# A change to a kernel

A Trainium2 kernel in raw Bass. Each change is traced through the code before it is run; then its result is given, and at the end why.

## The inputs

From the reference program:

~~~python
D_MODEL = 1024
BATCH = 1
SEQ = 256
DEPTH = 2
GRID_W = 64
CTX_LEN = 256
EPS = 1e-6
FOURIER_GROUPS = 4
FOURIER_GW = D_MODEL // 16
FOURIER_W = FOURIER_GROUPS * FOURIER_GW
CONV_W = D_MODEL // 4
CONV_K = 31
POOL_WINDOWS = (2, 4, 8, 16)
POOL_GW = D_MODEL // 16
POOL_W = len(POOL_WINDOWS) * POOL_GW
HEAD_DIM = 64
N_HEADS = D_MODEL // 128
N_KV_HEADS = N_HEADS // 4
Q_PER_KV = N_HEADS // N_KV_HEADS
Q_W = N_HEADS * HEAD_DIM
KV_W = N_KV_HEADS * HEAD_DIM
ROPE_THETA = 10000.0
Q_BLOCK = 128
N_BRANCH = 4
OFF_F = 0
OFF_C = OFF_F + FOURIER_W
OFF_P = OFF_C + 2 * CONV_W
OFF_Q = OFF_P + POOL_W
OFF_K = OFF_Q + Q_W
OFF_V = OFF_K + KV_W
OFF_G = OFF_V + KV_W
IN_W = OFF_G + N_BRANCH * D_MODEL
D_FF = ((8 * D_MODEL // 3 + 127) // 128) * 128
N_EXPERTS = 8
TOP_K = 2
D_FF_EXPERT = 7 * D_MODEL // 2
N_DENSE = (DEPTH + 1) // 2
N_MOE = DEPTH // 2
kernel_name = 'hybrid_parallel_fnet_conformer_pool_gqa_moe_dit'
_drawn_inputs = setup_inputs
def setup_inputs(seed: int = 0) -> dict:
    key = jax.random.key(seed)
    ks = jax.random.split(key, 28)
    L, D = DEPTH, D_MODEL
    return {
        'x': _normal(ks[0], (BATCH, SEQ, D), 1.0),
        'c': _normal(ks[1], (BATCH, D), 1.0),
        'ctx': _normal(ks[2], (BATCH, CTX_LEN, D), 1.0),
        'c_ctx': _normal(ks[3], (D,), 1.0),
        'w_mod': _normal(ks[4], (L, D, 6 * D), D ** -0.5),
        'b_mod': _normal(ks[5], (L, 6 * D), 0.02),
        'norm1_g': 1.0 + _normal(ks[6], (L, D), 0.02),
        'norm2_g': 1.0 + _normal(ks[7], (L, D), 0.02),
        'w_in': _normal(ks[8], (L, D, IN_W), D ** -0.5),
        'w_br_fourier': _normal(ks[9], (L, FOURIER_W, D), FOURIER_W ** -0.5),
        'conv_dw': _normal(ks[10], (L, CONV_K, CONV_W), CONV_K ** -0.5),
        'conv_b': _normal(ks[11], (L, CONV_W), 0.02),
        'conv_norm_g': 1.0 + _normal(ks[12], (L, CONV_W), 0.02),
        'w_br_conv': _normal(ks[13], (L, CONV_W, D), CONV_W ** -0.5),
        'pool_w': _normal(ks[14], (L, len(POOL_WINDOWS), POOL_GW, POOL_GW), POOL_GW ** -0.5),
        'pool_scale': 1.0 + _normal(ks[15], (L, POOL_W), 0.02),
        'w_br_pool': _normal(ks[16], (L, POOL_W, D), POOL_W ** -0.5),
        'q_norm_g': 1.0 + _normal(ks[17], (L, HEAD_DIM), 0.02),
        'k_norm_g': 1.0 + _normal(ks[18], (L, HEAD_DIM), 0.02),
        'w_br_attn': _normal(ks[19], (L, Q_W, D), Q_W ** -0.5),
        'w_out': _normal(ks[20], (L, D, D), D ** -0.5),
        'ffn_w1': _normal(ks[21], (N_DENSE, D, D_FF), D ** -0.5),
        'ffn_w3': _normal(ks[22], (N_DENSE, D, D_FF), D ** -0.5),
        'ffn_w2': _normal(ks[23], (N_DENSE, D_FF, D), D_FF ** -0.5),
        'moe_router': _normal(ks[24], (N_MOE, D, N_EXPERTS), D ** -0.5),
        'moe_w1': _normal(ks[25], (N_MOE, N_EXPERTS, D, D_FF_EXPERT), D ** -0.5),
        'moe_w3': _normal(ks[26], (N_MOE, N_EXPERTS, D, D_FF_EXPERT), D ** -0.5),
        'moe_w2': _normal(ks[27], (N_MOE, N_EXPERTS, D_FF_EXPERT, D), D_FF_EXPERT ** -0.5),
    }
def setup_inputs(seed=0):
    import zlib
    import numpy as np
    out = dict(_drawn_inputs(seed))
    spreads = {}
    factors = {'norm1_g': 3.011,
     'conv_b': 4.17,
     'conv_norm_g': 4.052,
     'q_norm_g': 5.44,
     'k_norm_g': 3.236,
     'norm2_g': 2.821}
    for name, (base, spread) in spreads.items():
        noise = np.random.default_rng([zlib.crc32(name.encode()), seed]).standard_normal(out[name].shape)
        drawn = base * np.exp(spread * noise) if base else spread * noise
        out[name] = jnp.asarray(drawn.astype(out[name].dtype))
    for name, factor in factors.items():
        out[name] = (out[name] * factor).astype(out[name].dtype)
    return out
~~~

## The kernel

This version passes the check below. Parts that the changes do not touch are left out, as marked.

~~~python
from contextlib import ExitStack
import numpy as np
import concourse.bass as bass
from concourse import mybir
F32 = mybir.dt.float32
F32R = mybir.dt.float32r
I32 = mybir.dt.int32
ALU = mybir.AluOpType
ACT = mybir.ActivationFunctionType
AX = mybir.AxisListType.X
P = 128
DEPTH, D, LAT, CTX = 2, 1024, 256, 256
T = LAT + CTX
KD = D // P
# ... lines 15 to 25 left out
BRANCH_ORDER = (0, 2, 3, 1)
BRANCH_K = (2, 2, 2, 4)
BLOCK_KV, BLOCK_Q, BLOCK_FC, BLOCK_GP, BLOCK_BRANCH, BLOCK_OUT, N_BLOCKS = 0, 1, 3, 5, 7, 23, 27
BLOCK_LEN = [KD * 256] * BLOCK_BRANCH + [(KD + BRANCH_K[i]) * 256 for i in BRANCH_ORDER for _ in range(4)] \
    + [KD * 256] * 4
SLOT_LEN = max(BLOCK_LEN)
# ... lines 32 to 37 stand in the diff
MOE_UNROLL = 4
MOE_TURNS = FE_TILES // MOE_UNROLL
CHUNK = 3 * D
BEFORE = {"ffn_y_free": 1, "scatter_free": 1, "moe_up_full": 2, "moe_down_full": 4, "moe_split": 4, "sums_read": 1}
COLS = {}
_at = 0
for _name, _n in (("b_mod", 48), ("norm1", 8), ("norm2", 8), ("conv_b", 2), ("conv_g", 2), ("pool_scale", 2),
# ... lines 45 to 47 left out
VEC_LEN = _at
CONST = {}
_at = 0
for _name, _n in (("ones", P), ("eps", 1), ("ident", P), ("heads", P), ("rot", P), ("dup0", P), ("dup1", P), ("chan_cos", P),
# ... lines 52 to 55 left out
CONST_LEN = _at
# ... lines 57 to 61 left out
def psum_order(layer):
    streams = range(2 - layer)
    order = ["norm1", "k", "v"] + [f"q{t}" for t in range(4)]
# ... lines 65 to 86 left out
TILES = [("k", BLOCK_KV, 0), ("v", BLOCK_KV, 1)] + [(f"q{t}", BLOCK_Q + t // 2, t % 2) for t in range(4)] \
# ... lines 88 to 90 left out
H_BEFORE = {(0, "norm1"): 0, (0, "norm2"): 2 * KD, (1, "norm1"): 4 * KD, (1, "norm2"): 6 * KD}
# ... lines 92 to 94 left out
def build(nc, xT_in, consts_in, pool_in, vec_in, cond_in, rows_in, router_in, first_in, mod_in, attn_in, ffn13_in, ffn2_in, moe_in, out):
    with ExitStack() as ctx:
        def sb(name, shape, dt=F32):
            return ctx.enter_context(nc.sbuf_tensor(name, shape, dt))
        sems = {}
        def S(name):
            if name not in sems:
                sems[name] = ctx.enter_context(nc.semaphore(name))
            return sems[name]
# ... lines 104 to 107 left out
        def at(name, shape, off=None, dt=F32, parts=P):
            n = int(np.prod(shape))
            if off is None:
                off = top[0]
                top[0] += (n + 7) // 8 * 8
            assert off + n <= room - 32, (name, off + n, room)
            return nc.alloc_sbuf_tensor_at(name, [parts, *shape], dt, offset=base + 4 * off)
        xT = at("xT", [KD, T])
        const = at("const", [CONST_LEN])
        vec = at("vec", [DEPTH, VEC_LEN])
        cond = at("cond", [2 * KD])
        cs = at("cs", [2 * KD])
        router = at("router", [KD, E])
        modT = at("modT", [DEPTH, 48, 2])
# ... lines 122 to 129 left out
        W = at("W", [MOE_UNROLL * CHUNK])
        slots = [W[:, s * SLOT_LEN:(s + 1) * SLOT_LEN] for s in range(RING)]
        f13 = [W[:, a:a + 2048].rearrange("p (m k f) -> p m k f", m=2, k=KD) for a in (0, 2048)]
        f2 = W[:, 4096:6144].rearrange("p (s d) -> p s d", s=2)
        mring = W[:, RING * SLOT_LEN:RING * SLOT_LEN + MOD_RING * D].rearrange("p (r k) -> p r k", r=MOD_RING)
        csb = [W[:, RING * SLOT_LEN + MOD_RING * D:], at("csb_ctx", [D])[:, :]]
# ... lines 136 to 139 left out
        junk = nc.alloc_sbuf_tensor_at("mod_junk", [P, D], mybir.dt.bfloat16, offset=base + 4 * rstd_at)
# ... lines 141 to 144 left out
        wh = at("tile_high", [TILE_RING, KD, P], dt=F32R)
        wl = at("tile_low", [TILE_RING, KD, P], dt=F32R)
        region = top[0]
        merged = at("merged", [KD, T])
        hsq = at("hsq", [5, T], region)
        Yf = at("Yf", [4, 2, 2 * P], region)
        Zp = at("Zp", [4, 2, P], region + 4 * T)
        pT = at("pT", [2, 4, 4, P], region)
# ... lines 153 to 165 left out
        fT = at("fT", [2, T])
        plT = at("plT", [2, T])
        attnT_at = top[0]
        attnT = at("attnT", [4, T])
        Xf = at("Xf", [2, T], attnT_at)
        Xp = at("Xp", [2, T], attnT_at + 2 * T)
# ... lines 172 to 180 stand in the diff
        f2l = at("f2_low", [2, D], dt=F32R)
        fsil = at("fsil", [2, T])
        fprod = at("fprod", [2, T])
        fah = at("fact_high", [2, T], dt=F32R)
        fal = at("fact_low", [2, T], dt=F32R)
        top[0] = shared
        Pm = at("Pm", [2, (E + 1) * SLOTS])
        PwT = at("PwT", [E * LAT])
        htok = at("htok", [2, D])
        ysum = at("ysum", [D])
# ... lines 191 to 199 left out
        m2h = at("m2_high", [4, D], dt=F32R)
        m2l = at("m2_low", [4, D], dt=F32R)
        Pw = at("Pw", [2, E, SLOTS])
        hT = at("hT", [KD, LAT], split_at + 3 * 4096)
        banks = [ctx.enter_context(nc.psum_tensor(f"bank{b}", [P, 512], F32)) for b in range(8)]
        def C(name):
            a, b = CONST[name]
            return const[:, a:b]
        def V(layer, name):
            a, b = COLS[name]
            return vec[:, layer, a:b]
        seq = C("seq").rearrange("p (c t) -> p c t", c=2)
        use = {}
        for layer in range(DEPTH):
            for name in psum_order(layer):
                use[layer, name] = (len(use) % 8, len(use) // 8)
        uses_to = [len(psum_order(0)), len(use)]
        def filled(eng, layer, name):
            b, k = use[layer, name]
            eng.wait_ge(S(f"bank_full{b}"), k + 1)
            return banks[b]
        def free(layer, name):
            return S(f"bank_free{use[layer, name][0]}")
        def read(eng, layer, name):
            eng.wait_ge(free(layer, name), use[layer, name][1] + 1)
# ... lines 225 to 230 left out
        def block_at(layer, idx):
            n = layer * N_BLOCKS + idx
            return n % RING, n // RING
        def raw_tile(layer, idx, col):
            w = slots[block_at(layer, idx)[0]][:, 0:KD * 256].rearrange("p (k n) -> p k n", k=KD)
            return w[:, :, col * P:(col + 1) * P]
        blk = ctx.enter_context(nc.Block())
        @blk.sync
        def _(sp):
            sp.dma_start(crow[:, :], rows_in).then_inc(S("rows_in"), 16)
# ... lines 241 to 253 stand in the diff
                for idx in range(N_BLOCKS):
                    s, _ = block_at(layer, idx)
                    n = BLOCK_LEN[idx]
                    last = idx - RING
                    if last >= BLOCK_OUT:
                        filled(sp, layer, f"out{2 * (last - BLOCK_OUT) + 1}")
                    elif last >= BLOCK_BRANCH:
                        b, part = divmod(last - BLOCK_BRANCH, 4)
                        filled(sp, layer, f"branch{BRANCH_ORDER[b]}{2 * part + 1}")
# ... lines 263 to 269 stand in the diff
                    if idx == BLOCK_GP:
                        filled(sp, layer, "k")
                        for c in range(2):
                            sp.dma_start(poolm[c][:, :, :], pool_in[:, c]).then_inc(S("poolm_in"), 16)
                if layer == 0:
                    filled(sp, layer, "out3")
                    sp.dma_start(f13[0], ffn13_in[0, 0].rearrange("p (m k f) -> p m k f", m=2, k=KD)) \
                        .then_inc(S("ffn13_in0"), 16)
                    filled(sp, layer, "out5")
                    sp.dma_start(f13[1], ffn13_in[0, 1].rearrange("p (m k f) -> p m k f", m=2, k=KD)) \
                        .then_inc(S("ffn13_in1"), 16)
                    sp.dma_start(f2, ffn2_in[0].rearrange("p (s d) -> p s d", s=2)).then_inc(S("ffn2_in"), 16)
                    with sp.Fori(1, F_TILES // 2) as i:
                        for s in range(2):
                            sp.wait_ge(S("ffn_low_ready"), 3 * i + (s - 2))
                            sp.dma_start(f13[s], ffn13_in[i, s].rearrange("p (m k f) -> p m k f", m=2, k=KD)) \
                                .then_inc(S(f"ffn13_in{s}"), 16)
                        sp.wait_ge(S("ffn_low_ready"), 3 * i)
                        sp.dma_start(f2, ffn2_in[i].rearrange("p (s d) -> p s d", s=2)).then_inc(S("ffn2_in"), 16)
                filled(sp, layer, "out7")
            def chunks(n):
                with sp.Fori(0, E * MOE_TURNS) as it:
                    for u in range(MOE_UNROLL):
                        m = it * MOE_UNROLL + (n * E * FE_TILES + u + 1)
                        slot = (u + 1) % MOE_UNROLL
                        sp.wait_ge(S("moe_split"), m + 1)
                        sp.dma_start(chunk[slot], moe_in[it * MOE_UNROLL + (u + 1)]).then_inc(S(f"chunk_in{slot}"), 16)
            sp.dma_start(chunk[0], moe_in[0]).then_inc(S("chunk_in0"), 16)
            chunks(0)
            sp.wait_ge(S("over_ready"), 1)
            over = sp.value_load(over_i[0:1, 0:1], min_val=0, max_val=LAT)
            sp.wait_ge(S("scatter_free"), 1 + 4 * E)
            with sp.If(over > SLOTS):
                chunks(1)
                sp.wait_ge(S("scatter_free"), 1 + 8 * E)
            sp.dma_start(out, xT[:, :, 0:LAT]).then_inc(S("out_done"), 16)
# ... lines 306 to 312 stand in the diff
                    pool.wait_ge(S("mod_tile_used"), n - MOD_RING + 1)
                pool.dma_start(mring[:, r], mod_in[n]).then_inc(S(f"mod_in{r}"), 16)
        @blk.tensor
        def _(pe):
            nxt = Next(pe)
            mm = pe.matmul
            def opened(layer, name):
                b, k = use[layer, name]
                if k:
                    pe.wait_ge(S(f"bank_free{b}"), k)
                return banks[b]
            def done(layer, name, ins):
                ins.then_inc(S(f"bank_full{use[layer, name][0]}"), 1)
            def block_ready(layer, idx):
                s, k = block_at(layer, idx)
                pe.wait_ge(S(f"block_in{s}"), 16 * (k + 1))
                return slots[s][:, 0:KD * 256].rearrange("p (k n) -> p k n", k=KD)
            def sum_squares(layer, name, n):
                ni = NORMS.index((layer, name))
                b = opened(layer, name)
                pe.wait_ge(S("square_used"), (ni + 1) * (KD - 1))
                mm(b[:, 0:n], C("ones"), root[:, 0:n], start=True, stop=False)
                pe.wait_ge(S("square_ready"), (ni + 1) * KD)
                done(layer, name, mm(b[:, 0:n], C("ones"), nsq[:, 1, 0:n], start=False, stop=True))
            def modulation():
                pe.wait_ge(S("rows_in"), 16)
                for s in range(2):
                    for hf in range(2):
                        mm(banks[2 * s + hf][:, :], crow[:, D + s * P:D + (s + 1) * P], crow[:, hf * 512:(hf + 1) * 512],
# ... lines 342 to 357 stand in the diff
                read(pe, layer, "dup1")
                def scores(u):
                    s, g, qt, j = units[u]
                    h = 4 * g + j
                    half = slice(64 * (h % 2), 64 * (h % 2) + 64)
                    a, z = (0, T) if s == 0 else (LAT, T)
                    q0 = s * LAT + qt * P
                    b = opened(layer, f"S{u}")
                    done(layer, f"S{u}", mm(b[:, 0:z - a], qk[half, 1 + h // 2, q0:q0 + P], kdup[half, g, a:z],
                                            start=True, stop=True))
                def turned(u):
# ... lines 369 to 371 left out
                    for c in range(4 - 2 * s):
                        last = pe.transpose(b[:, c * P:(c + 1) * P], prob[:, u % 3, c * P:(c + 1) * P], C("ident"))
                    done(layer, f"T{u}", last)
                def values(v):
# ... lines 376 to 384 left out
                    done(layer, f"V{v}", last)
# ... lines 386 to 392 left out
            def attention_half(layer):
                N = T if layer == 0 else LAT
                streams = range(2 - layer)
                last_stream = 1 - layer
                if layer:
                    sum_squares(layer, "norm1", T)
                def project(name, n=N):
                    t = layer * len(TILES) + TILE_NO[name]
                    r = t % TILE_RING
# ... lines 402 to 407 left out
                    done(layer, name, last)
# ... lines 409 to 411 left out
                for k in range(KD):
                    pe.wait_ge(S("h_ready"), H_BEFORE[layer, "norm1"] + 2 * (k + 1))
                    for (t, b), name in zip(pair, ("k", "v")):
                        r = t % TILE_RING
# ... lines 416 to 418 left out
                        if k == KD - 1:
                            done(layer, name, last)
# ... lines 421 to 423 left out
                for t in range(5):
# ... lines 425 to 427 left out
                    done(layer, f"heads{t}", mm(b[:, 0:n], C("heads"), hsq[:, t, 0:n], start=True, stop=True))
# ... lines 429 to 432 left out
                for c in range(4):
                    last = pe.transpose(b[:, c * P:(c + 1) * P], vch[:, c * P:(c + 1) * P], C("ident"))
                done(layer, "vtok", last)
                for t in range(5):
                    nxt("head_normed")
                    b = opened(layer, f"rot{t}")
                    done(layer, f"rot{t}", mm(b[:, 0:LAT], C("rot"), qk[:, t, 0:LAT], start=True, stop=True))
                both = const[:, CONST["chan_cos"][0]:CONST["chan_sin"][1]]
# ... lines 441 to 479 left out
                for bi, i in enumerate(BRANCH_ORDER):
# ... lines 481 to 487 left out
                    for j in range(KD):
                        hf, jj = divmod(j, 2)
                        s, k = block_at(layer, BLOCK_BRANCH + 4 * bi + hf)
                        pe.wait_ge(S(f"block_in{s}"), 16 * (k + 1))
# ... lines 492 to 577 left out
            mm(banks[5][:, 2 * E:3 * E], C("ones"), m[:, 1, :], start=False, stop=True).then_inc(S("rank_full"), 1)
# ... lines 579 to 586 left out
            def experts(n):
# ... lines 588 to 611 left out
                def expert(e, first=False):
# ... lines 613 to 621 left out
                    def turned(m, u):
                        pe.wait_ge(S("moe_product"), m + 1)
                        pe.transpose(banks[2 + u % 2][:, 0:SLOTS], mprod[:, u % 2, :], C("ident")).then_inc(S("moe_turned"), 1)
# ... lines 625 to 639 left out
                    if not first:
# ... lines 641 to 646 left out
                    if first:
# ... lines 648 to 658 left out
                    if first:
# ... lines 660 to 665 left out
                expert(0, first=True)
# ... lines 667 to 678 left out
        def _(act):
# ... lines 680 to 682 left out
            fn(cs[:, :], cond[:, :], ACT.Silu).then_inc(S("cs_ready"), 1)
            act.wait_ge(S("cs_ready"), 1)
            def modulation():
                for s in range(2):
                    for hf in range(2):
                        act.wait_ge(S("cond_spread"), 2 * s + hf + 1)
                        fn(csb[s][:, hf * 512:(hf + 1) * 512], banks[2 * s + hf][:, :], ACT.Silu).then_inc(S("cs_row_ready"), 1)
                act.wait_ge(S("const_early_in"), 16)
                act.wait_ge(S("x_in"), 16)
                squares(0, "norm1", T)
# ... lines 693 to 695 left out
            def squares(layer, name, n):
                for k in range(KD):
# ... lines 698 to 701 left out
                    if k == KD - 1:
                        fn(spare[:, :], C("eps"), ACT.Sqrt)
# ... lines 704 to 707 left out
                    if k >= 2:
                        nxt("square_used")
                    fn(nsq[:, k % 2, 0:n], xT[:, k, 0:n], ACT.Square).then_inc(S("square_ready"), 1)
                nxt("square_used")
            def norm(layer, name, n):
                if layer or name == "norm2":
# ... lines 714 to 719 stand in the diff
                        nxt("h_scaled")
                        bias = modT[:, layer, shift + k, s:s + 1]
                        if layer and name == "norm2":
                            fn(hT[:, k, :], hT[:, k, :], ACT.Identity, bias=bias).then_inc(S("h_ready"), 1)
                        else:
                            fn(hh[:, k, s * LAT:(s + 1) * LAT], ht[:, (2 * k + s) % 4, :], ACT.Identity, bias=bias) \
                                .then_inc(S("h_high_ready"), 1)
            def split(layer, n):
                if n >= len(TILES):
                    return
                _, idx, col = TILES[n]
                s, use0 = block_at(layer, idx)
                act.wait_ge(S(f"block_in{s}"), 16 * (use0 + 1))
                if n >= TILE_RING:
                    filled(act, layer, TILES[n - TILE_RING][0])
# ... lines 735 to 743 stand in the diff
                        n = T if t == 0 else N
                        b = filled(act, layer, name)
                        fn(hsq[:, t, 0:n], b[:, 0:n], ACT.Square).then_inc(S("head_square_ready"), 1)
                        fn(qk[:, t, 0:n], b[:, 0:n], ACT.Copy).then_inc(free(layer, name), 1)
                    split(layer, TILE_NO[name] + TILE_RING)
                for t in range(5):
                    n = T if t == 0 else N
                    b = filled(act, layer, f"heads{t}")
                    fn(hsq[:, t, 0:n], b[:, 0:n], ACT.Sqrt, bias=C("eps"), scale=1.0 / HD) \
                        .then_inc(free(layer, f"heads{t}"), 1)
                for c in range(2):
                    b = filled(act, layer, f"cg{c}")
                    fn(sg[:, c, 0:N], b[:, 0:N], ACT.Sigmoid).then_inc(free(layer, f"cg{c}"), 1)
                    split(layer, TILE_NO[f"cg{c}"] + TILE_RING)
                for c in range(2):
                    split(layer, TILE_NO[f"P{c}"] + TILE_RING)
# ... lines 760 to 769 left out
                for u in range(len(units) + LAG):
                    if u >= LAG:
                        keep_turned(u - LAG)
                    if u < len(units):
# ... lines 774 to 776 left out
                        fn(prob[:, u % 3, 0:n], b[:, 0:n], ACT.Exp, bias=stat[:, u % 4, 0:1], scale=HD ** -0.5,
                           accum_out=stat[:, u % 4, 1:2]).then_inc(free(layer, f"S{u}"), 1)
                step = 0
                for i in BRANCH_ORDER:
                    if i == 1:
# ... lines 782 to 785 left out
                        fn(root[:, 0:N], b[:, 0:N], ACT.Sqrt, bias=C("eps"), scale=1.0 / 256) \
# ... lines 787 to 790 left out
                    for j in range(KD):
# ... lines 792 to 798 left out
                        split(layer, TILE_NO[f"gate{i}{j}"] + TILE_RING)
# ... lines 800 to 803 left out
            def turn(i, last):
# ... lines 805 to 807 left out
                for s in range(2):
                    act.wait_ge(S("ffn_up1_full"), i * 2 + (s + 1))
                    fn(fsil[:, s, :], banks[2 * s][:, :], ACT.Silu).then_inc(S("ffn_silu_ready"), 1)
# ... lines 811 to 820 left out
            for r in range(4):
                act.wait_ge(S("htok_full"), r + 1)
                hf, t = divmod(r, 2)
                fn(htok[:, t, hf * 512:(hf + 1) * 512], banks[1 + r][:, :], ACT.Copy).then_inc(S("htok_ready"), 1)
            act.wait_ge(S("gap_ready"), 1)
            fn(R[:, ODDS, 0, 0:2], R[:, GAP, 0, 0:2], ACT.Exp).then_inc(S("odds_ready"), 1)
            def chunk_high(m, u, turn):
                act.wait_ge(S(f"chunk_in{u}"), turn * 16 + 16)
                act.wait_ge(S("moe_up_full"), m + 1)
                fn(m13h[:, u % 2], chunk[u][:, 0:2 * D].rearrange("p (k n) -> p k n", k=KD), ACT.Copy).then_inc(S("moe_up_high"), 1)
                act.wait_ge(S("moe_down_full"), m + 1)
                fn(m2h[:, u, :], chunk[u][:, 2 * D:CHUNK], ACT.Copy).then_inc(S("moe_down_high"), 1)
            def gathered_high(count):
                for hf in range(2):
                    act.wait_ge(S("gather_full"), count + (hf + 1))
                    fn(hgh[:, 4 * hf:4 * hf + 4, :], banks[6 + hf][:, :].rearrange("p (k s) -> p k s", k=4), ACT.Copy) \
                        .then_inc(S("gathered_high"), 1)
            def experts(n):
                def keep_weighted(half):
                    for r in range(2 * half, 2 * half + 2):
                        act.wait_ge(S("turned_full"), n * 4 + r + 1)
                        fn(PwT[:, r * 512:(r + 1) * 512], banks[6 + r % 2][:, :], ACT.Copy).then_inc(S("turned_read"), 1)
# ... lines 843 to 845 left out
                def sums(e):
                    act.wait_ge(S("moe_down_full"), e * FE_TILES + (n * E * FE_TILES + FE_TILES + 4))
                    fn(ysum[:, 0:512], banks[4][:, :], ACT.Copy)
                    fn(ysum[:, 512:D], banks[5][:, :], ACT.Copy).then_inc(S("sums_read"), 1)
                def expert(e, first=False):
                    m0 = e * FE_TILES + n * E * FE_TILES
                    turn0 = e * MOE_TURNS + n * E * MOE_TURNS
                    def silu(m, u):
                        act.wait_ge(S("moe_up_full"), m + 3)
                        fn(msil[:, u % 2, :], banks[u % 2][:, 0:P], ACT.Silu).then_inc(S("moe_silu"), 1)
                    def act_high(m, u):
                        act.wait_ge(S("moe_turned"), m + 1)
                        fn(mah[:, u % 2, :], banks[2 + u % 2][:, 0:SLOTS], ACT.Copy).then_inc(S("moe_act_high"), 1)
                    for u in range(MOE_UNROLL):
                        chunk_high(m0 + (u + 1), (u + 1) % 4, turn0 + (u + 1) // 4)
                        if u == 1 and not first:
# ... lines 862 to 865 left out
                        if u == 3 and first:
# ... lines 867 to 876 left out
                expert(0, first=True)
# ... lines 878 to 886 left out
        def _(dve):
            nxt = Next(dve)
            own = [0]
            tt, ts, stt = dve.tensor_tensor, dve.tensor_scalar, dve.scalar_tensor_tensor
# ... lines 891 to 897 left out
            def add_square(layer, name, k, n):
                if k < 1:
                    return
                ni = NORMS.index((layer, name))
                dve.wait_ge(S("square_ready"), ni * KD + k + 1)
                if k > 1:
                    dve.wait_ge(S("square_used"), ni * (KD - 1) + k)
                tt(root[:, 0:n], nsq[:, 0, 0:n] if k == 1 else root[:, 0:n], nsq[:, k % 2, 0:n], ALU.add) \
                    .then_inc(S("square_used"), 2 if k == 1 else 1)
            def spread(tile, s, start, out_):
                return dve.tensor_tensor_reduce(out=junk[:, :] if s else tile, in0=tile, in1=csb[s], scale=1.0,
                                                scalar=start, op0=ALU.mult, op1=ALU.add, accum_out=out_)
            def mod_tile(n):
                r = n % MOD_RING
                layer, col = (0, MOD_FIRST + n) if n < MOD_LATER else (1, 6 * KD - MOD_EXTRA + n - MOD_LATER)
                dve.wait_ge(S(f"mod_in{r}"), 16 * (n // MOD_RING + 1))
                if layer == 0:
                    if n:
                        dve.wait_ge(S("mod_tile_used"), n)
                    spread(mring[:, r], 1, vec[:, 0, col:col + 1], modT[:, 0, col, 1:2])
                spread(mring[:, r], 0, vec[:, layer, col:col + 1], modT[:, layer, col, 0:1]).then_inc(S("mod_tile_used"), 1)
# ... lines 919 to 939 stand in the diff
                gain = V(layer, name).unsqueeze(2).broadcast_to([P, KD, ns])
                a = (1 + 3 * n) * KD
                step(stt(out=scale[:, n, :, 0:ns], in0=modT[:, layer, a:a + KD, 0:ns], scalar=1.0, in1=gain,
                         op0=ALU.add, op1=ALU.mult))
            def slice_low(s, turn):
                dve.wait_ge(S("ffn_high_ready"), 3 * turn + (s + 1))
                tt(f13s[s][1][:], f13[s], f13s[s][0][:].bitcast(F32), ALU.subtract).then_inc(S("ffn_low_ready"), 1)
# ... lines 947 to 952 stand in the diff
                def low(s, k):
                    nxt("h_high_ready")
                    a = slice(s * LAT, (s + 1) * LAT)
                    stt(out=hl[:, k, a], in0=ht[:, (2 * k + s) % 4, :], scalar=modT[:, layer, shift + k, s:s + 1],
                        in1=hh[:, k, a].bitcast(F32), op0=ALU.add, op1=ALU.subtract).then_inc(S("h_ready"), 1)
                for m, (s, k) in enumerate(units):
# ... lines 959 to 962 left out
                    stt(out=hT[:, k, :] if whole else ht[:, (2 * k + s) % 4, :], in0=xT[:, k, s * LAT:(s + 1) * LAT],
# ... lines 964 to 968 left out
            def split(layer, n):
                if n >= len(TILES):
                    return
                _, idx, col = TILES[n]
                nxt("tile_high_ready")
                r = (layer * len(TILES) + n) % TILE_RING
                tt(wl[:, r], raw_tile(layer, idx, col), wh[:, r].bitcast(F32), ALU.subtract).then_inc(S("tile_low_ready"), 1)
            def attention_half(layer):
# ... lines 977 to 985 stand in the diff
                        b = filled(dve, layer, name)
                        dve.tensor_copy(vch[:, :], b[:, :]).then_inc(free(layer, name), 1)
                    elif name[0] == "F":
                        b = filled(dve, layer, name)
                        dve.tensor_copy(Xf[:, int(name[1]), 0:N], b[:, 0:N]).then_inc(free(layer, name), 1)
                    elif name[0] == "c":
# ... lines 992 to 994 left out
                    split(layer, TILE_NO[name] + TILE_RING)
# ... lines 996 to 1003 left out
                for c in range(2):
# ... lines 1005 to 1007 left out
                    tt(y, y, sg[:, c, 0:N].rearrange("p (s t) -> p s t", t=LAT), ALU.mult).then_inc(S("conv_gated"), 1)
                    split(layer, TILE_NO[f"cg{c}"] + TILE_RING)
                for c in range(2):
                    b = filled(dve, layer, f"P{c}")
                    dve.tensor_copy(Xp[:, c, 0:N], b[:, 0:N]).then_inc(free(layer, f"P{c}"), 1)
                    split(layer, TILE_NO[f"P{c}"] + TILE_RING)
# ... lines 1014 to 1017 left out
                cos = C("cos").unsqueeze(1).broadcast_to([P, 5, LAT])
                step(tt(hsq[:, :, 0:LAT], qk[:, :, 0:LAT], cos, ALU.mult))
                for t in range(5):
                    b = filled(dve, layer, f"rot{t}")
                    tt(hsq[:, t, LAT:T], b[:, 0:LAT], C("sin"), ALU.mult).then_inc(free(layer, f"rot{t}"), 1)
                for t in range(5):
                    read(dve, layer, f"rot{t}")
                tt(qk[:, :, 0:LAT], hsq[:, :, 0:LAT], hsq[:, :, LAT:T], ALU.add).then_inc(S("roped"), 1)
# ... lines 1026 to 1075 left out
                def tap(k, c):
# ... lines 1077 to 1079 left out
                    if k == 0:
                        step(ts(dst, src, w, V(layer, "conv_b")[:, c:c + 1], ALU.mult, ALU.add), lag=1)
                    else:
                        step(stt(out=dst, in0=src, scalar=w, in1=dst, op0=ALU.mult, op1=ALU.add), lag=1)
                taps = [(k, c) for k in range(CONV_K) for c in range(2)]
                for bi, i in enumerate(BRANCH_ORDER):
# ... lines 1086 to 1093 left out
                    for j in range(KD):
# ... lines 1095 to 1097 left out
                        if bi == 0:
                            tt(merged[:, j, 0:N], sg[:, n % 2, 0:N], b[:, 0:N], ALU.mult).then_inc(free(layer, f"branch{i}{j}"), 1)
                        else:
                            tt(sq[:, n % 2, 0:N], sg[:, n % 2, 0:N], b[:, 0:N], ALU.mult).then_inc(free(layer, f"branch{i}{j}"), 1)
                            read(dve, layer, f"branch{i}{j}")
                            add = tt(merged[:, j, 0:N], merged[:, j, 0:N], sq[:, n % 2, 0:N], ALU.add)
                            if bi == 3:
                                add.then_inc(S("merged_ready"), 1)
                            else:
                                step(add)
                        split(layer, TILE_NO[f"gate{i}{j}"] + TILE_RING)
# ... lines 1109 to 1118 left out
                if layer == 0:
                    dve.wait_ge(S("mod_tile_used"), MOD_LATER)
                    gains(0, "norm2")
                for j in range(KD):
                    add_square(layer, "norm2", j - 1, N)
# ... lines 1124 to 1126 left out
                        mod_tile(MOD_LATER + j - 1)
                    b = filled(dve, layer, f"out{j}")
                    for s in range(ns):
                        x = xT[:, j, s * LAT:(s + 1) * LAT]
                        last = stt(out=x, in0=b[:, s * LAT:(s + 1) * LAT], scalar=modT[:, layer, 2 * KD + j, s:s + 1], in1=x,
                                   op0=ALU.mult, op1=ALU.add)
# ... lines 1133 to 1139 stand in the diff
                for q in range(2):
                    dve.wait_ge(S(f"mod_in{q}"), (2 * i + pair) * 16 + 16 * ((MOD_LATER + MOD_EXTRA) // MOD_RING + 1))
                    if pair == 0:
                        dve.wait_ge(S("mod_tile_used"), i * 4 + (MOD_LATER + MOD_EXTRA + q))
                        spread(mring[:, q], 1, 0.0, msum[:, 0, q, 1:2])
                    spread(mring[:, q], 0, 0.0, msum[:, pair, q, 0:1]).then_inc(S("mod_tile_used"), 1)
# ... lines 1146 to 1148 left out
                bias = vec[:, 1, bass.ds(a, 2)].unsqueeze(2).broadcast_to([P, 2, ns])
                tt(modT[:, 1, bass.ds(a, 2), 0:ns], msum[:, pair, :, 0:ns], bias, ALU.add).then_inc(S("mod_pair_kept"), 1)
            def turn(i, last):
                dve.wait_ge(S("ffn_high_ready"), 3 * i + 3)
                tt(f2l[:, :, :], f2, f2h[:, :, :].bitcast(F32), ALU.subtract).then_inc(S("ffn_low_ready"), 1)
                for s in range(2):
# ... lines 1155 to 1157 left out
                    tt(fprod[:, s, :], fsil[:, s, :], banks[2 * s + 1][:, :], ALU.mult).then_inc(S("ffn_product_ready"), 1)
                    dve.wait_ge(S("ffn_act_high_ready"), i * 2 + (s + 1))
                    tt(fal[:, s, :], fprod[:, s, :], fah[:, s, :].bitcast(F32), ALU.subtract).then_inc(S("ffn_act_ready"), 1)
# ... lines 1161 to 1163 left out
                for d in range(KD):
                    if last:
                        add_square(1, "norm1", d - 1, T)
                    dve.wait_ge(S("ffn_y_full"), i * KD + (d + 1))
                    for s in range(2):
                        x = xT[:, d, s * LAT:(s + 1) * LAT]
                        last_ins = stt(out=x, in0=banks[4 + d % 4][:, s * LAT:(s + 1) * LAT],
                                       scalar=modT[:, 0, 5 * KD + d, s:s + 1], in1=x, op0=ALU.mult, op1=ALU.add)
# ... lines 1172 to 1179 left out
            gains(1, "norm1")
            gains(1, "norm2")
            attention_half(1)
            dve.wait_ge(S("logits_full"), 1)
            for t in range(2):
                step(dve.tensor_copy(R[:, LOGITS, t], banks[6 * t][:, 0:E]))
            iota8 = C("iota8")
# ... lines 1187 to 1195 left out
            step(stt(out=R[:, REST], in0=R[:, FIRST], scalar=-3.0e38, in1=R[:, LOGITS], op0=ALU.mult, op1=ALU.add))
            choose(REST, SECOND, 2)
            tt(R[:, MASK], R[:, FIRST], R[:, SECOND], ALU.add).then_inc(S("mask_ready"), 1)
            dve.wait_ge(S("mask_ready"), 1)
            tt(R[:, GAP, 0, 0:2], top[:, 2:4], top[:, 0:2], ALU.subtract).then_inc(S("gap_ready"), 1)
            dve.wait_ge(S("rank_full"), 1)
            step(ts(R[:, EQUAL], R[:, MASK], -1.0, 1000.0, ALU.add, ALU.mult))
            step(tt(R[:, RANK], banks[5][:, 0:2 * E].rearrange("p (t e) -> p t e", t=2), R[:, MASK], ALU.mult))
            step(tt(R[:, RANK], R[:, RANK], R[:, EQUAL], ALU.add))
            def weights():
                dve.wait_ge(S("odds_ready"), 1)
                odds, w = R[:, ODDS, 0, 0:2], R[:, WEIGHT, 0]
                step(ts(R[:, GAP, 0, 2:4], odds, 1.0, None, ALU.add))
                step(dve.reciprocal(w[:, 0:2], R[:, GAP, 0, 2:4]))
                step(tt(w[:, 2:4], w[:, 0:2], odds, ALU.mult))
                for t in range(2):
                    step(ts(R[:, FIRST, t], R[:, FIRST, t], w[:, t:t + 1], None, ALU.mult))
                    step(stt(out=R[:, COMB, t], in0=R[:, SECOND, t], scalar=w[:, 2 + t:3 + t], in1=R[:, FIRST, t],
                             op0=ALU.mult, op1=ALU.add))
            step(dve.tensor_reduce(over_f[:, :], banks[5][:, 2 * E:3 * E], AX, ALU.max))
            dve.tensor_copy(over_i[:, :], over_f[0:1, :]).then_inc(S("over_ready"), 1)
            def chunk_low(m, u):
                dve.wait_ge(S("moe_up_high"), m + 1)
                tt(m13l[:, u % 2], chunk[u][:, 0:2 * D].rearrange("p (k n) -> p k n", k=KD), m13h[:, u % 2].bitcast(F32),
                   ALU.subtract).then_inc(S("moe_up_low"), 1)
                dve.wait_ge(S("moe_down_high"), m + 1)
                tt(m2l[:, u, :], chunk[u][:, 2 * D:CHUNK], m2h[:, u, :].bitcast(F32), ALU.subtract).then_inc(S("moe_split"), 1)
# ... lines 1223 to 1228 left out
            def experts(n):
# ... lines 1230 to 1259 left out
                def expert(e, first=False):
                    m0 = e * FE_TILES + n * E * FE_TILES
                    def product(m, u):
                        dve.wait_ge(S("moe_silu"), m + 1)
                        tt(mprod[:, u % 2, :], msil[:, u % 2, :], banks[u % 2][:, P:2 * P], ALU.mult).then_inc(S("moe_product"), 1)
# ... lines 1265 to 1295 left out
def constants():
# ... lines 1297 to 1301 left out
    put("ones", np.ones((P, P)))
# ... lines 1303 to 1322 left out
    s = np.concatenate([np.cos(t), np.sin(t)], axis=1).reshape(2, P, 512)
# ... lines 1324 to 1341 left out
def tiled(w, width):
    k, n = w.shape
    return w.reshape(k // P, P, n // width, width).transpose(2, 1, 0, 3).reshape(n // width, P, k // P * width)
def columns(v):
    return np.ascontiguousarray(v.reshape(-1, P).T)
def layout(a):
    a = {k: np.asarray(v) for k, v in a.items()}
    x = np.concatenate([a["x"][0], a["ctx"][0]], axis=0)
    vec = np.zeros((P, DEPTH, VEC_LEN), np.float32)
    attn = np.zeros((DEPTH, N_BLOCKS, P, SLOT_LEN), np.float32)
    for l in range(DEPTH):
        def put(name, v):
            vec[:, l, COLS[name][0]:COLS[name][1]] = v
        put("b_mod", columns(a["b_mod"][l]))
        put("norm1", columns(a["norm1_g"][l]))
# ... lines 1357 to 1371 left out
        attn[l, BLOCK_KV, :, 0:KD * 256] = tiled(w[:, off_k:off_g], 256)[0]
        attn[l, BLOCK_Q:BLOCK_FC, :, 0:KD * 256] = tiled(w[:, off_q:off_k], 256)
        attn[l, BLOCK_FC:BLOCK_BRANCH, :, 0:KD * 256] = tiled(w[:, 0:1024], 256)
        branch = [a["w_br_fourier"][l], a["w_br_conv"][l], a["w_br_pool"][l], a["w_br_attn"][l]]
        for b, i in enumerate(BRANCH_ORDER):
            at = BLOCK_BRANCH + 4 * b
            attn[l, at:at + 4, :, 0:KD * 256] = tiled(w[:, off_g + i * D:off_g + (i + 1) * D], 256)
            attn[l, at:at + 4, :, KD * 256:(KD + BRANCH_K[i]) * 256] = tiled(branch[i], 256)
        attn[l, BLOCK_OUT:, :, 0:KD * 256] = tiled(a["w_out"][l], 256)
    consts, pool = constants()
# ... lines 1382 to 1388 stand in the diff
    turns = F_TILES // 2
    ffn13 = np.stack([tiled(f1, P), tiled(f3, P)], axis=2).reshape(turns, 2, P, 2 * D)
    ffn2 = f2.reshape(turns, 2, P, D).transpose(0, 2, 1, 3).reshape(turns, P, 2 * D)
    moe = np.empty((E * FE_TILES + 1, P, CHUNK), np.float32)
    for e in range(E):
        rows = moe[e * FE_TILES:(e + 1) * FE_TILES]
        up = rows[:, :, 0:2 * D].reshape(FE_TILES, P, KD, 2, P)
        up[:, :, :, 0] = tiled(a["moe_w1"][0, e], P).reshape(FE_TILES, P, KD, P)
        up[:, :, :, 1] = tiled(a["moe_w3"][0, e], P).reshape(FE_TILES, P, KD, P)
        rows[:, :, 0:2 * D] = up.reshape(FE_TILES, P, 2 * D)
        rows[:, :, 2 * D:] = a["moe_w2"][0, e].reshape(FE_TILES, P, D)
    moe[-1] = moe[0]
    return {
        "xT": np.ascontiguousarray(x.T.reshape(KD, P, T).transpose(1, 0, 2)),
        "consts": consts,
        "pool_windows": pool,
        "vectors": vec,
# ... lines 1406 to 1408 left out
        "w_mod_first": first,
# ... lines 1410 to 1415 left out
def kernel(**inputs):
# ... lines 1417 to 1424 left out
    return np.ascontiguousarray(got.transpose(2, 1, 0).reshape(1, LAT, D))
~~~

## The check

Each version is built for the chip and then run in the instruction-level simulator with its race detector on. The run must end, and the outputs must be finite and agree with the reference within bounds. A version can fail by a data race, a semaphore race, a deadlock, NaN or inf, wrong values, a read of memory that it has not written, or a refusal by the build. The simulator fills memory that was never written with NaN and refuses most reads of bytes that still belong to an earlier tile. The race detector takes semaphore waits and drains, with what follows from them, as order. Queue order serves between TensorE's matmuls and transposes, except in the row-tile case below; on another engine it does not order a compute instruction's write after an earlier compute instruction's read, whatever the distance. It also counts as data races, when nothing orders them, two engines on one PSUM bank and 32-partition quadrant, reads included; two matmuls from different row tiles of one tiling mode into one bank and quadrant; and two Pool instructions in which different Q7 cores both read or both write the same 16 partitions, the cores being counted from each operand's start partition. A wait on an engine's compute instruction covers its earlier compute instructions. Most reads of SBUF or PSUM bytes last written under another tensor's name are refused, padding included.

## Change 1, to the kernel above

~~~diff
--- before.py
+++ after.py
@@ -32,6 +32,8 @@
 RING = 3
 TILE_RING = 3
 MOD_FIRST = 2 * KD
+MOD_ROWS = 5
+MOD_COLS = MOD_FIRST - MOD_ROWS
 MOD_LATER = 6 * KD - MOD_FIRST
 MOD_EXTRA = 4
 MOD_RING = 2
@@ -172,9 +174,9 @@
         ht = at("ht", [4, LAT], attnT_at)
         nsq = sg
         top[0] = shared
-        shift0 = at("shift_tiles", [KD, D])
+        first_rows = at("first_rows", [MOD_ROWS, D])
         crow = at("cond_rows", [D + 2 * P], parts=2)
-        scale0 = at("scale_tiles", [KD, KD, P], region)
+        first_cols = at("first_cols", [MOD_COLS, KD, P], region)
         top[0] = after_h
         f13s = [[at(f"f13_{part}{s}", [2, KD, P], dt=F32R) for part in ("high", "low")] for s in range(2)]
         f2h = at("f2_high", [2, D], dt=F32R)
@@ -241,13 +243,25 @@
             sp.dma_start(cond[:, :], cond_in).then_inc(S("cond_in"), 16)
             sp.dma_start(vec[:, :, :], vec_in).then_inc(S("vec_in"), 16)
             early = CONST["eps"][1]
-            for j in range(KD):
-                sp.dma_start(shift0[:, j], first_in[j]).then_inc(S(f"shift_tile_in{j}"), 16)
-                sp.dma_start(scale0[:, j], first_in[KD + j].rearrange("p (k n) -> p k n", k=KD)) \
-                    .then_inc(S(f"scale_tile_in{j}"), 16)
-                if j == 1:
-                    sp.dma_start(const[:, 0:early], consts_in[:, 0:early]).then_inc(S("const_early_in"), 16)
-                    sp.dma_start(xT[:, :, :], xT_in).then_inc(S("x_in"), 16)
+            def row_tile(j):
+                sp.dma_start(first_rows[:, j], first_in[j]).then_inc(S(f"first_row_in{j}"), 16)
+            def col_tile(j):
+                sp.dma_start(first_cols[:, j], first_in[MOD_ROWS + j].rearrange("p (k n) -> p k n", k=KD)) \
+                    .then_inc(S(f"first_col_in{j}"), 16)
+            row_tile(0)
+            col_tile(0)
+            sp.dma_start(const[:, 0:early], consts_in[:, 0:early]).then_inc(S("const_early_in"), 16)
+            row_tile(1)
+            col_tile(1)
+            sp.dma_start(xT[:, :, :], xT_in).then_inc(S("x_in"), 16)
+            for j in range(2, MOD_ROWS):
+                row_tile(j)
+                for c in range(2 * j - 2, 2 * j):
+                    col_tile(c)
+            col_tile(MOD_COLS - 3)
+            sp.dma_start(slots[0][:, 0:BLOCK_LEN[0]], attn_in[0, 0, :, 0:BLOCK_LEN[0]]).then_inc(S("block_in0"), 16)
+            for j in range(MOD_COLS - 2, MOD_COLS):
+                col_tile(j)
             for layer in range(DEPTH):
                 if layer:
                     sp.wait_ge(S("ffn_low_ready"), 3 * F_TILES // 2)
@@ -263,7 +277,8 @@
                     elif last >= 0:
                         tiles = [t for t, (_, b, _) in enumerate(TILES) if b == last]
                         sp.wait_ge(S("tile_low_ready"), layer * len(TILES) + tiles[-1] + 1)
-                    sp.dma_start(slots[s][:, 0:n], attn_in[layer, idx, :, 0:n]).then_inc(S(f"block_in{s}"), 16)
+                    if layer or idx:
+                        sp.dma_start(slots[s][:, 0:n], attn_in[layer, idx, :, 0:n]).then_inc(S(f"block_in{s}"), 16)
                     if layer == 0 and idx == 1:
                         sp.dma_start(const[:, early:], consts_in[:, early:]).then_inc(S("const_in"), 16)
                         sp.dma_start(router[:, :, :], router_in).then_inc(S("router_in"), 16)
@@ -306,7 +321,7 @@
             sp.wait_ge(S("out_done"), 16)
         @blk.gpsimd
         def _(pool):
-            pool.wait_ge(S("mod_shift_ready"), KD)
+            pool.wait_ge(S("mod_cols_read"), 1)
             for n in range(MOD_LATER + 6 * KD):
                 r, turn = n % MOD_RING, n // MOD_RING
                 if turn:
@@ -342,16 +357,24 @@
                            start=True, stop=True).then_inc(S("cond_spread"), 1)
                 pe.wait_ge(S("cs_ready"), 1)
                 pe.wait_ge(S("const_early_in"), 16)
-                for j in range(KD):
-                    pe.wait_ge(S(f"scale_tile_in{j}"), 16)
+                b = banks[use[0, "norm1"][0]]
+                for j in range(MOD_COLS):
+                    pe.wait_ge(S(f"first_col_in{j}"), 16)
                     for k in range(KD):
-                        last = mm(banks[4][:, 2 * j:2 * j + 2], scale0[:, j, k, :], cs[:, 2 * k:2 * k + 2],
+                        last = mm(banks[4][:, 2 * j:2 * j + 2], first_cols[:, j, k, :], cs[:, 2 * k:2 * k + 2],
                                   start=k == 0, stop=k == KD - 1)
-                    if j == KD - 2:
+                    if j == 3:
                         pe.wait_ge(S("cs_row_ready"), 4)
-                        sum_squares(0, "norm1", T)
-                last.then_inc(S("mod_scale_full"), 1)
-                pe.wait_ge(S("mod_scale_read"), 1)
+                    if 3 <= j < 7:
+                        for k in range(2 * j - 6, 2 * j - 4):
+                            pe.wait_ge(S("square_ready"), k + 1)
+                            square = mm(b[:, :], C("ones"), nsq[:, k % 2, :], start=k == 0, stop=k == KD - 1)
+                            if k == KD - 1:
+                                done(0, "norm1", square)
+                            else:
+                                square.then_inc(S("square_used"), 1)
+                last.then_inc(S("mod_cols_full"), 1)
+                pe.wait_ge(S("mod_cols_read"), 1)
             def attention(layer):
                 units = attention_units(layer)
                 read(pe, layer, "vtok")
@@ -714,6 +737,9 @@
                     squares(layer, name, n)
                 b = filled(act, layer, name)
                 fn(root[:, 0:n], b[:, 0:n], ACT.Sqrt, bias=C("eps"), scale=1.0 / D).then_inc(free(layer, name), 1)
+                if layer == 0 and name == "norm1":
+                    for t in range(2):
+                        split(layer, t)
                 shift = 0 if name == "norm1" else 3 * KD
                 for k in range(KD):
                     for s in range(n // LAT):
@@ -735,9 +761,11 @@
                 fn(wh[:, (layer * len(TILES) + n) % TILE_RING], raw_tile(layer, idx, col), ACT.Copy).then_inc(S("tile_high_ready"), 1)
             def attention_half(layer):
                 N = T if layer == 0 else LAT
-                for n in range(TILE_RING):
-                    split(layer, n)
+                if layer:
+                    for n in range(2):
+                        split(layer, n)
                 norm(layer, "norm1", T)
+                split(layer, 2)
                 for name in ("k", "v", "q0", "q1", "q2", "q3", "F0", "F1", "ca0", "ca1"):
                     if name in ("k", "q0", "q1", "q2", "q3"):
                         t = 0 if name == "k" else int(name[1]) + 1
@@ -919,21 +947,20 @@
             def modulation():
                 dve.wait_ge(S("vec_in"), 16)
                 dve.wait_ge(S("cs_row_ready"), 4)
-                for j in range(KD):
-                    if j >= 5:
-                        for k in range(1 + 2 * (j - 5), 3 + 2 * (j - 5)):
-                            add_square(0, "norm1", k, T)
-                    dve.wait_ge(S(f"shift_tile_in{j}"), 16)
+                for j in range(MOD_ROWS):
+                    dve.wait_ge(S(f"first_row_in{j}"), 16)
                     if j:
-                        dve.wait_ge(S("mod_shift_ready"), j)
-                    spread(shift0[:, j], 1, vec[:, 0, j:j + 1], modT[:, 0, j, 1:2])
-                    spread(shift0[:, j], 0, vec[:, 0, j:j + 1], modT[:, 0, j, 0:1]).then_inc(S("mod_shift_ready"), 1)
-                bias = vec[:, 0, KD:2 * KD].unsqueeze(2).broadcast_to([P, KD, 2])
-                dve.wait_ge(S("mod_scale_full"), 1)
-                tt(modT[:, 0, KD:2 * KD, :], banks[4][:, 0:2 * KD].rearrange("p (q v) -> p q v", v=2), bias, ALU.add) \
-                    .then_inc(S("mod_scale_read"), 1)
-                dve.wait_ge(S("mod_scale_read"), 1)
-                dve.wait_ge(S("mod_shift_ready"), KD)
+                        dve.wait_ge(S("mod_row_ready"), j)
+                    spread(first_rows[:, j], 1, vec[:, 0, j:j + 1], modT[:, 0, j, 1:2])
+                    spread(first_rows[:, j], 0, vec[:, 0, j:j + 1], modT[:, 0, j, 0:1]).then_inc(S("mod_row_ready"), 1)
+                dve.wait_ge(S("mod_row_ready"), MOD_ROWS)
+            def first_columns():
+                bias = vec[:, 0, MOD_ROWS:MOD_FIRST].unsqueeze(2).broadcast_to([P, MOD_COLS, 2])
+                dve.wait_ge(S("mod_cols_full"), 1)
+                tt(modT[:, 0, MOD_ROWS:MOD_FIRST, :], banks[4][:, 0:2 * MOD_COLS].rearrange("p (q v) -> p q v", v=2), bias, ALU.add) \
+                    .then_inc(S("mod_cols_read"), 1)
+                dve.wait_ge(S("mod_cols_read"), 1)
+                gains(0, "norm1")
             def gains(layer, name):
                 n = int(name == "norm2")
                 ns = 2 - (layer and n)
@@ -947,6 +974,8 @@
             def norm(layer, name, n):
                 read(dve, layer, name)
                 step(dve.reciprocal(rstd[:, 0:n], root[:, 0:n]))
+                if layer == 0 and name == "norm1":
+                    first_columns()
                 whole = layer == 1 and name == "norm2"
                 shift = 0 if name == "norm1" else 3 * KD
                 units = [(s, k) for k in range(KD) for s in range(n // LAT)]
@@ -977,9 +1006,10 @@
                 N = T if layer == 0 else LAT
                 ns = 2 - layer
                 units = attention_units(layer)
-                for n in range(TILE_RING):
+                for n in range(2):
                     split(layer, n)
                 norm(layer, "norm1", T)
+                split(layer, 2)
                 step(dve.memset(ypad[:, :, :, :], 0.0))
                 for name in ("k", "v", "q0", "q1", "q2", "q3", "F0", "F1", "ca0", "ca1"):
                     if name == "v":
@@ -1133,7 +1163,6 @@
                     last.then_inc(free(layer, f"out{j}"), 1)
                 norm(layer, "norm2", N)
             modulation()
-            gains(0, "norm1")
             dve.wait_ge(S("x_in"), 16)
             attention_half(0)
             def mod_pair(i, pair):
@@ -1382,7 +1411,7 @@
     cond = np.stack([a["c"][0].reshape(KD, P), a["c_ctx"].reshape(KD, P)], axis=2)
     cond_rows = np.concatenate([np.stack([a["c"][0], a["c_ctx"]]), np.repeat(np.eye(2, dtype=np.float32), P, axis=1)], axis=1)
     mod0, mod1 = (a["w_mod"][l].T.reshape(6 * KD, P, D) for l in range(DEPTH))
-    first = np.concatenate([mod0[:KD], tiled(a["w_mod"][0][:, D:2 * D], P)])
+    first = np.concatenate([mod0[:MOD_ROWS], tiled(a["w_mod"][0][:, MOD_ROWS * P:MOD_FIRST * P], P)])
     pairs = [t for i in range(F_TILES // 2) for t in (2 * i, 2 * i + 1, F_TILES + 2 * i, F_TILES + 2 * i + 1)]
     later = np.concatenate([mod0[MOD_FIRST:], mod1[6 * KD - MOD_EXTRA:], mod1[pairs]])
     f1, f3, f2 = a["ffn_w1"][0], a["ffn_w3"][0], a["ffn_w2"][0]
~~~

### Trace

1. The hunks in order.
 - Constants: `MOD_ROWS` = 5, `MOD_COLS` = 16 - 5 = 11.
 - Buffers: `first_rows` [5, D] at `shared`, with `crow` behind it; `first_cols` [11, KD, P] at `region`, formerly 8 tiles.
 - SP: new load order, and block 0 is loaded ahead of the layer loop, with `if layer or idx`.
 - Pool: its opening wait becomes `mod_cols_read` 1.
 - PE: 11 column tiles into bank 4, with eight square matmuls into the norm1 bank among them.
 - ACT: layer 0 splits of tiles 0 and 1 come after the norm1 Sqrt; tile 2 comes after `norm`.
 - DVE: five row tiles, no `add_square` for norm1 of layer 0; new `first_columns` with `gains` inside `norm`; tile 2 split after `norm`.
 - Host: `first` is cut at column 640.

2. Host and indices. `mod0[:5]` is (5, P, D). `tiled(w[:, 640:2048], 128)` is (11, P, 1024). Together they make 16 tiles as before. SP reads `first_in[j]` for rows 0..4 and `first_in[5 + j]` for columns. Trips: columns 0, 1, then j=2 gives 2,3; j=3 gives 4,5; j=4 gives 6,7; then `MOD_COLS - 3` = 8, block 0, then 9 and 10. Each of the 11 is loaded once, with its own semaphore. Per-tile semaphores number 16, as before.

3. Block 0. Is it loaded twice, or not at all? The early DMA adds 16 to `block_in0`; the loop skips only layer 0, idx 0. Slot 0 is next loaded at idx 3, behind `tile_low_ready` >= 2, which follows both splits' `block_in0` wait. Slot 0 is W[0:3072]; `mring` starts at 9216 and `csb[0]` at 11264, so no live bytes are hit.

4. PE banks. `use[0, "norm1"]` is (0, 0), bank 0. `cond_spread` filled banks 0..3, and ACT reads them. Can a square matmul meet ACT's read of bank 0? `if j == 3: pe.wait_ge(S("cs_row_ready"), 4)` stands before the first square. Bank 1 for "k" is covered by the same wait.

5. Open groups. The norm1 group in bank 0 stays open while bank 4 groups start. The Trainium skill's PSUM page says `first_mm` clears bits only in its own 2 KiB bank and quadrants, so bank 0 keeps its bits. In bank 4 each j finishes before the next starts, and cleared bits do not change finished columns. 22 columns fit.

6. Squares handshake. j=3 does k=0,1; j=4 does 2,3; j=5 does 4,5; j=6 does 6,7. PE waits `square_ready` k+1. ACT writes slot 0 again at k=2 after `square_used` 1, that is, after the k=0 matmul. At k=7 it needs 6, the k=5 matmul, the last reader of slot 1. The increments number 7 (k=0..6), and the closing `nxt` takes 7. The old DVE code gave 2 + 5 = 7, so the norm2 base `ni * (KD - 1)` = 7 still holds.

7. Two engines now increment `square_used`. Can norm2's increments from DVE mix with PE's? DVE's first one waits `square_ready` 10, which ACT raises after having waited for 7. All of PE's increments are therefore ordered ahead.

8. `root` is no longer written by DVE for this norm. Its first writer is ACT's Sqrt from bank 0, and DVE reads it after `read(dve, layer, name)`. The written bytes are the read ones, 512 columns. The final square carries `done`, so `filled(act, ...)` sees k=7 finished and nsq free.

9. Does the reordering make a cycle? DVE: five rows, x_in, then `split(0, 0)` waits `tile_high_ready` 1. ACT gives it after `filled` on bank 0, `block_in0` and Sqrt. Bank 0 needs PE up to j=6, which needs column tiles 0..6, `cs_row_ready` and ACT's squares. None of these waits on DVE. DVE then passes norm1's `read`, takes the reciprocal, and waits `mod_cols_full`; PE needs only columns 7..10 for that. PE then waits `mod_cols_read`, which DVE raises in `first_columns`. ACT waits for `h_scaled` only after its two splits. No cycle.

10. Tile 2 (q0, block 1, slot 1). Both ACT and DVE now take order 0, 1, norm, 2, so the shared counts agree in both layers. SP issues block 1 without a wait. Block 3 needs tiles 0 and 1 only, and block 4 comes after. The q0 projection needs the third low tile, which no longer precedes the norm, but nothing in the norm waits for it. The k/v pair's own tile wait is in left-out lines.

11. `first_columns` operands. `in0` is PSUM bank 4, 22 columns viewed [11, 2]; bias is SBUF; output `modT[:, 0, 5:16, :]`. Only one input is PSUM, which VectorE may read. `b_mod` starts at column 0 of `vec`, so 5:16 matches. The write is followed by a wait on `mod_cols_read`, then `gains` reads columns 8..15. The skill warns that DVE's DRAIN does not secure read-after-write, and this wait supplies it.

12. Rows. `mod_row_ready` counts 1..5; j waits j, and the closing wait is 5. `junk` shares bytes with rstd, whose reciprocal comes after that closing wait. ACT's bias reads of modT columns 0..7 follow `h_scaled`, issued after both waits. All 16 columns by two streams are written: 0..4 by rows, 5..15 by the tt.

13. Pool. The removed wait on `mod_shift_ready` did not guard memory that `mring` uses; the new wait comes inside norm1. Does any `mod_tile` come earlier on DVE and starve? DVE's path up to `first_columns` is modulation, two splits and the reciprocal, none of them using `mod_in`. `mod_cols_read` is also later than the last row, so Pool starts no earlier.

14. Space and overlap. `first_rows` plus `crow` shrink from 9472 to 6400 floats at `shared`. `first_cols` grows from 8192 to 11264 floats at `region`. Merged, fT, plT and attnT alone take 4096 + 1024 + 1024 + 2048 = 8192, with 13 left-out lines of allocations between, so the new end likely stays under the attention buffers' end. What live bytes lie in region + 8192..11264? `ht` at attnT_at is written by DVE only after `mod_cols_read`, which follows all column matmuls. hsq, Yf, qk and ypad are all written after the norm. Only `nsq = sg` is written while columns 3..10 are still arriving; the offset of `sg` is in the left-out lines, and so are the offsets of `shared`, `root` and `rstd`. No printed line puts any of them inside the range.

15. Writes of hh and hl over `first_rows` and `crow`, should they overlap: ACT and DVE write them after `h_scaled` and `mod_cols_read`, when DVE has waited for row 5 and PE has long finished `cond_spread`. The early wh and wl writes of tiles 0 and 1 come after the Sqrt, behind PE's square matmuls and thus behind its reads of `crow`. Were they to share bytes with `first_cols`, that would matter, but wh and wl are allocated before `region = top[0]`.

16. Weighing. Handshake counts, banks, load indices and modT coverage all close on printed lines. The riskiest access is ACT's nsq write beside the larger `first_cols`, whose separation rests on unprinted offsets. In the printed lines the riskiest new order is square matmuls in bank 0 after ACT's reads, closed by `pe.wait_ge(S("cs_row_ready"), 4)`. The forecast is a pass; a data race on nsq would be the failure if `sg` lay in the added 3072 floats.

Verdict before the run: it passes the check (chance of passing: 77 in 100).

### Result

The version passed the check.

## Why change 1 passed

A near version failed with a data race:

~~~text
RaceCondition: Single-core race (core 0)
WRITE(rstd_67) without proper synchronization with prior op WRITE(mod_junk_68) which is DVE instruction #17, but this WRITE is only synchronized with DVE instructions through #16.
[cut]
~~~

From that version to this one:

~~~diff
--- before.py
+++ after.py
@@ -954,4 +954,5 @@
                     spread(first_rows[:, j], 1, vec[:, 0, j:j + 1], modT[:, 0, j, 1:2])
                     spread(first_rows[:, j], 0, vec[:, 0, j:j + 1], modT[:, 0, j, 0:1]).then_inc(S("mod_row_ready"), 1)
+                dve.wait_ge(S("mod_row_ready"), MOD_ROWS)
             def first_columns():
                 bias = vec[:, 0, MOD_ROWS:MOD_FIRST].unsqueeze(2).broadcast_to([P, MOD_COLS, 2])
@@ -960,5 +961,4 @@
                     .then_inc(S("mod_cols_read"), 1)
                 dve.wait_ge(S("mod_cols_read"), 1)
-                dve.wait_ge(S("mod_row_ready"), MOD_ROWS)
                 gains(0, "norm1")
             def gains(layer, name):
~~~

The easiest place to break was the scratch shared by the row tiles and the norm. `junk` is allocated at `base + 4 * rstd_at`, and each `spread(first_rows[:, j], 1, ...)` writes it. The next DVE write of those bytes is `dve.reciprocal(rstd[:, 0:n], root[:, 0:n])` in `norm`.

Inside the loop, the waits reach `mod_row_ready` 4, so the fifth tile's `junk` write is not covered. `dve.wait_ge(S("mod_row_ready"), MOD_ROWS)` at the end of `modulation()` covers it: the fifth increment sits on the following `spread`, and a wait on an engine's compute instruction covers its earlier compute instructions.

The near version had that wait in `first_columns()`, which `norm` calls after the reciprocal. `x_in`, `tile_high_ready` and ACT's release of the norm1 bank carry no order from the last `spread`. The message names the pair: a write of `rstd_67` against a write of `mod_junk_68`, DVE instruction #17, with order only through #16. The kernel before the change had `dve.wait_ge(S("mod_shift_ready"), KD)` at the end of `modulation()`.

The deciding rule, that DVE queue order does not order these two writes, comes from the message. The other handshakes close too, `square_used` at 7 among them.

On a chip. No chip run of this version is shown, and a pass in the simulator leaves that open.

The trace in hindsight. Step 12 decided it: `junk` "shares bytes with rstd, whose reciprocal comes after that closing wait".

Step 14 is false in "Only `nsq = sg` is written while columns 3..10 are still arriving". `xT` is requested after columns 0 and 1, so squares may run while 2..10 arrive. ACT's Sqrt into `root` needs PE only up to j=6, so it may run while 7..10 arrive; the `wh` and `wl` splits and the reciprocal into `rstd` also come after the `block_in0` wait, and block 0 is queued after column 8, so they may run while 9 and 10 arrive.

Step 14 rested on left-out offsets of `sg`, `shared`, `root` and `rstd`; step 10 left the k/v pair's tile wait unseen. The pass settles both for the simulator. Step 16 ranked other accesses above the `junk` pair, the one a near version broke.

To carry over. When a DVE wait moves or its block is split in two, list every scratch buffer aliased to a later output, and check that the wait covering the scratch's last write still stands before the first write under the other name.
